# Start of the kernel and first fox blocks: input loads regrouped on one queue, gain columns packed with the transposed input, and split, transpose and constant waits reordered over the first blocks

A Trainium2 kernel in raw Bass, reviewed for correctness before it was run.

## The reference

~~~python
import jax, jax.numpy as jnp
from jax import lax
import numpy as np
D_MODEL = 2048
BATCH = 1
SEQ = 256
DEPTH = 2
N_MIXERS = 2
FOX_HEADS = 16
FOX_HEAD_DIM = D_MODEL // FOX_HEADS
RET_HEADS = 8
RET_QK_DIM = D_MODEL // RET_HEADS
RET_V_DIM = 2 * RET_QK_DIM
D_FF = 4 * D_MODEL
Q_BLOCK = 128
RET_CHUNK = 128
RMS_EPS = 1e-6
ROPE_BASE = 10000.0
N_FOX = (DEPTH + 1) // 2
N_RET = DEPTH // 2
kernel_name = "fox_retnet_hybrid_trunk"
def rmsnorm(x, g):
    x32 = x.astype(jnp.float32)
    y = x32 * lax.rsqrt(jnp.mean(jnp.square(x32), axis=-1, keepdims=True) + RMS_EPS)
    return (y * g.astype(jnp.float32)).astype(x.dtype)
def fox_mixer(h, wq, wk, wv, wf, bf, wo):
    B, S, _ = h.shape
    H, dh = FOX_HEADS, FOX_HEAD_DIM
    def heads(w):
        return (h @ w).reshape(B, S, H, dh).transpose(0, 2, 1, 3).astype(jnp.float32)
    q = heads(wq) * (dh ** -0.5)
    k = heads(wk)
    v = heads(wv)
    log_f = jax.nn.log_sigmoid((h @ wf + bf).astype(jnp.float32))
    c = jnp.cumsum(log_f, axis=1).transpose(0, 2, 1)
    nb = S // Q_BLOCK
    q_blocks = q.reshape(B, H, nb, Q_BLOCK, dh).transpose(2, 0, 1, 3, 4)
    c_blocks = c.reshape(B, H, nb, Q_BLOCK).transpose(2, 0, 1, 3)
    k_pos = jnp.arange(S)
    def one_block(args):
        qi, ci, bi = args
        q_pos = bi * Q_BLOCK + jnp.arange(Q_BLOCK)
        logits = jnp.einsum('bhqd,bhkd->bhqk', qi, k) + ci[..., None] - c[:, :, None, :]
        logits = jnp.where(k_pos[None, :] <= q_pos[:, None], logits, -jnp.inf)
        p = jax.nn.softmax(logits, axis=-1)
        return jnp.einsum('bhqk,bhkd->bhqd', p, v)
    o = lax.map(one_block, (q_blocks, c_blocks, jnp.arange(nb)))
    o = o.transpose(1, 0, 3, 2, 4).reshape(B, S, H * dh)
    return o.astype(h.dtype) @ wo
def rotary(x, pos):
    half = x.shape[-1] // 2
    inv = ROPE_BASE ** (-jnp.arange(half, dtype=jnp.float32) / half)
    ang = pos[:, None] * inv[None, :]
    cos, sin = jnp.cos(ang), jnp.sin(ang)
    x1, x2 = x[..., :half], x[..., half:]
    return jnp.concatenate([x1 * cos - x2 * sin, x1 * sin + x2 * cos], axis=-1)
def retention_mixer(h, wq, wk, wv, wg, gn, wo):
    B, S, _ = h.shape
    H, dk, dv, C = RET_HEADS, RET_QK_DIM, RET_V_DIM, RET_CHUNK
    pos = jnp.arange(S, dtype=jnp.float32)
    q = (h @ wq).reshape(B, S, H, dk).transpose(0, 2, 1, 3).astype(jnp.float32)
    k = (h @ wk).reshape(B, S, H, dk).transpose(0, 2, 1, 3).astype(jnp.float32)
    v = (h @ wv).reshape(B, S, H, dv).transpose(0, 2, 1, 3).astype(jnp.float32)
    q = rotary(q, pos)
    k = rotary(k, pos) * (dk ** -0.5)
    log_gamma = jnp.log1p(-jnp.exp2(-5.0 - jnp.arange(H, dtype=jnp.float32)))
    idx = jnp.arange(C, dtype=jnp.float32)
    diff = idx[:, None] - idx[None, :]
    decay_in = jnp.where(diff >= 0,
                         jnp.exp(log_gamma[:, None, None] * jnp.maximum(diff, 0.0)), 0.0)
    q_decay = jnp.exp(log_gamma[:, None] * (idx + 1.0))[:, :, None]
    k_decay = jnp.exp(log_gamma[:, None] * (C - 1.0 - idx))[:, :, None]
    chunk_decay = jnp.exp(log_gamma * C)[:, None, None]
    nc = S // C
    qc = q.reshape(B, H, nc, C, dk).transpose(2, 0, 1, 3, 4)
    kc = k.reshape(B, H, nc, C, dk).transpose(2, 0, 1, 3, 4)
    vc = v.reshape(B, H, nc, C, dv).transpose(2, 0, 1, 3, 4)
    def step(state, xs):
        qi, ki, vi = xs
        inner = jnp.einsum('bhid,bhjd->bhij', qi, ki) * decay_in
        o = (jnp.einsum('bhij,bhje->bhie', inner, vi)
             + jnp.einsum('bhid,bhde->bhie', qi * q_decay, state))
        state = chunk_decay * state + jnp.einsum('bhjd,bhje->bhde', ki * k_decay, vi)
        return state, o
    state0 = jnp.zeros((B, H, dk, dv), jnp.float32)
    _, o = lax.scan(step, state0, (qc, kc, vc))
    o = o.transpose(1, 0, 3, 2, 4).reshape(B, S, H, dv)
    o = o * lax.rsqrt(jnp.mean(jnp.square(o), axis=-1, keepdims=True) + RMS_EPS)
    o = o.reshape(B, S, H * dv) * gn.astype(jnp.float32)
    gate = jax.nn.silu((h @ wg).astype(jnp.float32))
    return (gate * o).astype(h.dtype) @ wo
def sqrelu_mlp(h, w_up, w_down):
    return jnp.square(jax.nn.relu(h @ w_up)) @ w_down
def setup_inputs(seed: int = 0) -> dict:
    key = jax.random.key(seed)
    ks = jax.random.split(key, 24)
    D = D_MODEL
    def w(k, shape, fan_in):
        return jax.random.normal(k, shape, jnp.float32) * (fan_in ** -0.5)
    def gain(k, shape):
        return 1.0 + 0.05 * jax.random.normal(k, shape, jnp.float32)
    fd = FOX_HEADS * FOX_HEAD_DIM
    rk = RET_HEADS * RET_QK_DIM
    rv = RET_HEADS * RET_V_DIM
    return {
        "x": jax.random.normal(ks[0], (BATCH, SEQ, D), jnp.float32),
        "fox_norm": gain(ks[1], (N_FOX, D)),
        "fox_wq": w(ks[2], (N_FOX, D, fd), D),
        "fox_wk": w(ks[3], (N_FOX, D, fd), D),
        "fox_wv": w(ks[4], (N_FOX, D, fd), D),
        "fox_wf": w(ks[5], (N_FOX, D, FOX_HEADS), D),
        "fox_bf": jax.random.uniform(ks[6], (N_FOX, FOX_HEADS), jnp.float32, 1.0, 5.0),
        "fox_wo": w(ks[7], (N_FOX, fd, D), fd),
        "ret_norm": gain(ks[8], (N_RET, D)),
        "ret_wq": w(ks[9], (N_RET, D, rk), D),
        "ret_wk": w(ks[10], (N_RET, D, rk), D),
        "ret_wv": w(ks[11], (N_RET, D, rv), D),
        "ret_wg": w(ks[12], (N_RET, D, rv), D),
        "ret_gn": gain(ks[13], (N_RET, rv)),
        "ret_wo": w(ks[14], (N_RET, rv, D), rv),
        "mlp_norm": gain(ks[15], (DEPTH, D)),
        "mlp_up": w(ks[16], (DEPTH, D, D_FF), D),
        "mlp_down": w(ks[17], (DEPTH, D_FF, D), D_FF),
        "final_norm": gain(ks[18], (D,)),
    }
def reference(x, fox_norm, fox_wq, fox_wk, fox_wv, fox_wf, fox_bf, fox_wo,
              ret_norm, ret_wq, ret_wk, ret_wv, ret_wg, ret_gn, ret_wo,
              mlp_norm, mlp_up, mlp_down, final_norm):
    h = x
    for layer in range(DEPTH):
        j = layer // N_MIXERS
        if layer % N_MIXERS == 0:
            h = h + fox_mixer(rmsnorm(h, fox_norm[j]), fox_wq[j], fox_wk[j], fox_wv[j],
                              fox_wf[j], fox_bf[j], fox_wo[j])
        else:
            h = h + retention_mixer(rmsnorm(h, ret_norm[j]), ret_wq[j], ret_wk[j], ret_wv[j],
                                    ret_wg[j], ret_gn[j], ret_wo[j])
        h = h + sqrelu_mlp(rmsnorm(h, mlp_norm[layer]), mlp_up[layer], mlp_down[layer])
    return rmsnorm(h, final_norm)
_drawn_inputs = setup_inputs
def setup_inputs(seed=0):
    import zlib
    import numpy as np
    out = dict(_drawn_inputs(seed))
    spreads = {}
    factors = {'ret_gn': 3.155}
    for name, (base, spread) in spreads.items():
        noise = np.random.default_rng([zlib.crc32(name.encode()), seed]).standard_normal(out[name].shape)
        drawn = base * np.exp(spread * noise) if base else spread * noise
        out[name] = __import__('jax').numpy.asarray(drawn.astype(out[name].dtype))
    for name, factor in factors.items():
        out[name] = (out[name] * factor).astype(out[name].dtype)
    return out
~~~

## The kernel before

This version passed the check below.

Parts that the change does not touch are left out, as marked.

~~~python
from contextlib import ExitStack
import concourse.bass as bass
from concourse import mybir
from concourse.alu_op_type import AluOpType as ALU
F32 = mybir.dt.float32
F32R = mybir.dt.float32r
ACT = mybir.ActivationFunctionType
AX_X = mybir.AxisListType.X
P = 128
D = 2048
S = 256
TOKS = S // P
NB = 512
KT = D // P
PER_SLOT = 2
SLOTS = KT // PER_SLOT
SW = PER_SLOT * NB
RAW = 4
QUADS = D // NB
FOX_HEADS, FOX_DIM = 16, 128
HPG = NB // FOX_DIM
GROUPS = FOX_HEADS // HPG
RET_HEADS, RET_QK, RET_V = 8, 256, 512
RET_HALF = RET_HEADS // 2
D_FF = 8192
SUPER = D_FF // D
EPS = 1e-6
MASKED = -3e38
FOX_BLOCKS = GROUPS * 3 + QUADS
MLP_BLOCKS = SUPER * 2 * QUADS
RET_BLOCKS = 2 * (RET_HALF * 3 + QUADS)
WF_COLS = KT * 2 * FOX_HEADS
BLOCKS = FOX_BLOCKS + RET_BLOCKS + 2 * MLP_BLOCKS
PAIRS = MLP_BLOCKS // 2
RING = 6
RING_AT = SLOTS - RING
RING_FIRST = (4, 0)
RAW_MLP = 6
LOADS = 2 * SLOTS
SEVEN = 7
KT_SEVEN = 4
REST = SLOTS - KT_SEVEN // PER_SLOT
# ... lines 43 to 50 left out
MLP_TILES = tiles_before(PAIRS)
MLP_USED = MLP_TILES - 2 * PAIRS
# ... lines 53 to 62 left out
    while t < 0 and i > 0:
        i -= 1
        t += tiles_of(i)
    return (i, t) if t >= 0 else None
C_ID, C_TRI, C_ONE, C_MASK = 0, P, 2 * P, 3 * P
C_COS = C_MASK + 3 * P
C_SIN = C_COS + TOKS * P
C_PICK = C_SIN + TOKS * P
C_END = C_PICK + HPG
XT_PIECES = ((0, 1), (1, 2), (2, 4), (4, 8), (8, 12), (12, 16))
WARM = 5
LO_ROW = 32
C_ROWS = LO_ROW + HPG
class Tally:
    def __init__(self, *names):
        self.base = dict.fromkeys(names, 0)
        self.off = dict.fromkeys(names, 0)
    def __call__(self, name, more=0):
        base, off = self.base[name], self.off[name] + more
        return off if isinstance(base, int) and base == 0 else base + off
    def up(self, name, by=1):
        self.off[name] += by
    def loop(self, eng, n, body, **per_round):
        before, start = dict(self.base), dict(self.off)
        with eng.Fori(0, n) as i:
            for k, d in per_round.items():
                self.base[k] = i * d + before[k]
            body(i)
        moved = {k: self.off[k] - start[k] for k in self.off if self.off[k] != start[k]}
        assert moved == per_round, (moved, per_round)
        for k, d in per_round.items():
            self.base[k] = before[k]
            self.off[k] = start[k] + n * d
def build_trunk(nc, x, x_t, w_stream, gain_t, gains, gn, wf, bf, consts, decay, out):
    with ExitStack() as ctx:
        def sb(name, cols, dt=F32, parts=P):
            return ctx.enter_context(nc.sbuf_tensor(name, [parts, cols], dt))
        def sem(name):
            return ctx.enter_context(nc.semaphore(name))
        def pair(name):
            return [sem(f"{name}{t}") for t in range(TOKS)]
        h = sb("h", TOKS * D)
        xT_hi, xT_lo = sb("xT_hi", TOKS * D, F32R), sb("xT_lo", TOKS * D, F32R)
        aT_hi, aT_lo = sb("aT_hi", TOKS * D, F32R), sb("aT_lo", TOKS * D, F32R)
        raw = sb("raw", RAW * SW)
        w_hi, w_lo = sb("w_hi", SLOTS * SW, F32R), sb("w_lo", SLOTS * SW, F32R)
        const = sb("const", C_END)
        gain = sb("gain", D)
        gain_cols = sb("gain_cols", KT)
        stage = [sb(f"stage{t}", NB) for t in range(TOKS)]
        evac = [sb(f"evac{t}", NB) for t in range(TOKS)]
        wf_split = sb("wf_split", max(WF_COLS + P - 2 * FOX_HEADS, 6 * P), F32R)
        negc = wf_split[0:C_ROWS, 0:3 * P]
        pick = wf_split[0:C_ROWS, 3 * P:3 * P + HPG]
        stat = sb("stat", 160)
        scratch = sb("scratch", 21 * 256)
        log_f_group = sb("log_f_group", TOKS * C_ROWS)
        ident = const[:, C_ID:C_ID + P]
# ... lines 121 to 140 left out
        assert at[0] <= 160
        def cut(start, n):
            return scratch[:, start:start + n]
        kT, qT = cut(0, HPG * S), cut(1024, HPG * S)
        v_fox = [cut(2048 + t * NB, NB) for t in range(TOKS)]
        probs = [cut(3072 + b * 384, 384) for b in range(2)]
        pT = cut(3840, HPG * 384)
        wf_raw = cut(0, KT * FOX_HEADS)
        gate_z, gate_a, gate_e, gate_l, gate_m = (cut(3840 + 32 * n, 32) for n in range(5))
        gate_parts = cut(4096, TOKS * 2 * FOX_HEADS)
        gate_rows = scratch[0:2 * FOX_HEADS, 4352:4352 + S]
        log_f = sb("log_f", TOKS * FOX_HEADS)
        bias_f = cut(4672, FOX_HEADS)
        xT_raw = cut(KT * FOX_HEADS, KT * S)
        qkT = cut(0, 4 * S)
        v_hi, v_lo = ([part[:, (t + 1) * D - NB:(t + 1) * D] for t in range(TOKS)] for part in (aT_hi, aT_lo))
        gate_r = [cut(2048 + t * NB, NB) for t in range(TOKS)]
        inner = cut(3072, 384)
        inner_hi, inner_lo = wf_split[:, 0:3 * P], wf_split[:, 3 * P:6 * P]
        decay_t = cut(3456, 384)
        gn_t = cut(3840, RET_V)
        rot = cut(4352, 4 * S)
        y = raw
# ... lines 164 to 174 left out
        def bank(name):
            return ctx.enter_context(nc.psum_tensor(name, [P, NB], F32))
# ... lines 177 to 181 left out
        hi_made = sem("hi_made")
        lo_made = sem("lo_made")
        w_used = sem("w_used")
        acc_done = pair("acc_done")
        acc_out = pair("acc_out")
        staged = pair("staged")
        tr_done = pair("tr_done")
        tr_hi = pair("tr_hi")
        tr_out = pair("tr_out")
        gain_cols_in = sem("gain_cols_in")
        x_in = pair("x_in")
        xT_in = [sem(f"xT_in{n}") for n in range(len(XT_PIECES))]
        xT_hi_made, xT_made = sem("xT_hi_made"), sem("xT_made")
        half_in, half_hi, half_made = sem("half_in"), sem("half_hi"), sem("half_made")
        warm_set = sem("warm_set")
        gain_in = sem("gain_in")
        ident_in, const_in = sem("ident_in"), sem("const_in")
        wf_in, bias_in = sem("wf_in"), sem("bias_in")
        zeros_set = sem("zeros_set")
# ... lines 201 to 258 left out
        def wait_sum(eng, m, i, tau):
            eng.wait_ge(sum_made, 4 * sevens(m, i) + (TAU1, TAU3, TAU2, TAU4).index(tau) + 1)
        @block.sync
        def _(sp):
            def load_slot(s):
                if s >= RAW:
                    sp.wait_ge(lo_made, s - RAW + 1)
                sp.dma_start(raw[:, s % RAW * SW:(s % RAW + 1) * SW], w_stream[0, s]).then_inc(raw_in[s % RAW], 16)
            def load_xT(piece):
                c = slice(XT_PIECES[piece][0] * S, XT_PIECES[piece][1] * S)
                sp.dma_start(xT_raw[:, c], x_t[:, c]).then_inc(xT_in[piece], 16)
            def load_x(t):
                sp.dma_start(h[:, t * D:(t + 1) * D], x[t * P:(t + 1) * P, :]).then_inc(x_in[t], 16)
            sp.dma_start(raw[:, 0:NB], w_stream[0, 0][:, 0:NB]).then_inc(half_in, 16)
            sp.dma_start(raw[:, NB:SW], w_stream[0, 0][:, NB:SW]).then_inc(raw_in[0], 16)
            load_xT(2)
            for s in range(1, RAW):
                load_slot(s)
                load_xT(s + 2)
            load_slot(4)
            load_slot(5)
            load_x(0)
            load_slot(6)
            load_slot(7)
            sp.dma_start(wf_raw, wf).then_inc(wf_in, 16)
            load_x(1)
            sp.dma_start(const[:, 0:P], consts[:, 0:P]).then_inc(ident_in, 16)
            sp.dma_start(const[:, P:C_END], consts[:, P:C_END]).then_inc(const_in, 16)
            def load_blocks(first, last, before):
                with sp.Fori(first, last) as b:
                    for s in range(SLOTS):
                        sp.wait_ge(lo_made, b * SLOTS + (s - RAW + 1 - before * SLOTS))
                        sp.dma_start(raw[:, s % RAW * SW:(s % RAW + 1) * SW],
                                     w_stream[bass.ds(b, 1), s].rearrange("o p n -> (o p) n")
                                     ).then_inc(raw_in[s % RAW], 16)
            def load_mlp(m, first, blocks):
                for i in range(PAIRS):
                    for load in range(LOADS):
                        n = i * LOADS + load
                        if n < RAW:
                            sp.wait_ge(lo_made, blocks * SLOTS - RAW + n + 1)
                        elif n >= RAW_MLP:
                            b = n - RAW_MLP
                            sp.wait_ge(mlp_lo, tile_count(m, b // LOADS, last_tile_of_load(b // LOADS, b % LOADS)))
                        block, s = block_and_slot(i, load)
                        sp.dma_start(mlp_raw(i, load), w_stream[first + 2 * i + block, s]
                                     ).then_inc(mlp_raw_in[n % RAW_MLP], 16)
            load_blocks(1, FOX_BLOCKS, 0)
            load_mlp(0, FOX_BLOCKS, FOX_BLOCKS)
            b = FOX_BLOCKS + MLP_BLOCKS
            for s in range(SLOTS):
                if s < RAW:
                    n = (PAIRS * LOADS - 1 - s) // RAW_MLP * RAW_MLP + s
                    sp.wait_ge(mlp_lo, tile_count(0, n // LOADS, last_tile_of_load(n // LOADS, n % LOADS)))
                else:
                    sp.wait_ge(lo_made, FOX_BLOCKS * SLOTS + s - RAW + 1)
                sp.dma_start(raw[:, s % RAW * SW:(s % RAW + 1) * SW], w_stream[b, s]).then_inc(raw_in[s % RAW], 16)
            load_blocks(b + 1, b + RET_BLOCKS, MLP_BLOCKS)
            load_mlp(1, b + RET_BLOCKS, FOX_BLOCKS + RET_BLOCKS)
            sp.wait_ge(scaled_dve, 1)
            sp.dma_start(out[0:P, :], y[:, 0:D]).then_inc(stored, 16)
            for n in range(QUADS):
                if n < QUADS // 2:
                    sp.wait_ge(scaled_dve, 2 + n)
                else:
                    sp.wait_ge(scaled_act, n - QUADS // 2 + 1)
                c = slice(n * NB, (n + 1) * NB)
                sp.dma_start(out[P:2 * P, c], y[:, D + n * NB:D + (n + 1) * NB]).then_inc(stored, 16)
            sp.wait_ge(stored, 16 * (1 + QUADS))
        @block.gpsimd
        def _(pool):
            pool.memset(wf_split[:, WF_COLS:].bitcast(F32), 0.0).then_inc(zeros_set, 1)
            pool.memset(log_f_group[:, :], 0.0).then_inc(zeros_set, 1)
            pool.dma_start(bias_f, bf).then_inc(bias_in, 16)
            fox_staged = QUADS
            mlp_staged = SUPER * QUADS + QUADS
            ret_staged = RET_HEADS * 2 + QUADS
            last_use = [0, fox_staged, fox_staged + mlp_staged, fox_staged + mlp_staged + ret_staged]
            def load_gain(n):
                for t in range(TOKS):
                    wait(pool, staged[t], last_use[n])
                pool.dma_start(gain[:, :], gains[n]).then_inc(gain_in, 16)
            pool.wait_ge(lo_made, SLOTS)
            load_gain(0)
            load_gain(1)
            load_gain(2)
            T = Tally("head", "block")
            T.up("block", FOX_BLOCKS)
            pool.wait_ge(mlp_lo, MLP_TILES)
            def head(i):
                wait(pool, inner_made, T("head"))
                wait(pool, gated[1], T("head"))
                pool.dma_start(decay_t, decay[bass.ds(T("head"), 1)].rearrange("o p n -> (o p) n")
                               ).then_inc(table_in, 16)
                pool.dma_start(gn_t, gn[bass.ds(T("head"), 1)].rearrange("o p n -> (o p) n")
                               ).then_inc(table_in, 16)
                pool.wait_ge(table_in, T("head") * 32 + 32)
                for t in range(TOKS):
                    pool.wait_ge(acc_out[t], T("block") + 3)
                    pool.tensor_tensor(gate_r[t], gate_r[t], gn_t, ALU.mult).then_inc(gated[t], 1)
                T.up("head")
                T.up("block", 3)
# ... lines 361 to 366 left out
        def _(pe):
            T = Tally("block", "tr0", "tr1", "staged0", "staged1", "group", "ret_head")
            def product(lhs, tok, first, last, fresh=False):
                hi_t, lo_t = lhs
                for s in range(first, last):
# ... lines 372 to 375 left out
                    if tok == 0:
                        pe.wait_ge(lo_made, T("block") * SLOTS + (s + 1))
                    for kk in range(PER_SLOT):
                        kt = s * PER_SLOT + kk
# ... lines 380 to 466 left out
            def scores(j):
# ... lines 468 to 472 left out
                if j >= 2:
                    pe.wait_ge(score_out, T("group") * HPG + (j - 1))
                ones_at_j = pick[:, j:j + 1].broadcast_to([C_ROWS, P])
                q, k = qT[:, j * S:(j + 1) * S], kT[:, j * S:(j + 1) * S]
# ... lines 477 to 479 left out
            def transpose_probs(j):
                b = mix[j % 2]
                pe.wait_ge(probs_made, T("group") * HPG + (j + 1))
                if j >= 2:
                    pe.wait_ge(pT_out, T("group") * HPG + (j - 1))
                for part in range(3):
                    m = pe.transpose(b[:, part * P:(part + 1) * P], probs[j % 2][:, part * P:(part + 1) * P], ident)
                m.then_inc(pT_done, 1)
            def mix_values(tok, blocks_ago):
                pe.wait_ge(acc_out[tok], T("block", 1 - blocks_ago))
                pe.wait_ge(pT_out, T("group") * HPG)
                wait(pe, tr_out[tok], T(f"tr{tok}"))
                for j in range(HPG):
# ... lines 493 to 530 left out
                product(xT, 1, 7, 8)
                T.up("block")
            def mix_pending():
                mix_values(1, 1)
            for s in range(SLOTS):
                both_of_slot(mix, s)
            T.up("block")
            forget_gate()
            pe.wait_ge(ident_in, 16)
            pe.wait_ge(const_in, 16)
            both_of_slot(acc, 0)
            batch(0, by_act=True, blocks_ago=1)
            both_of_slot(acc, 1)
            k_pending()
            both_of_slot(acc, 2)
            turn_gate()
            both_of_slot(acc, 3)
            product(xT, 0, 4, 8)
            product(xT, 1, 4, 6)
            q_own_and_cum()
            product(xT, 1, 6, 8)
            T.up("block")
            def group_and_k(i):
                run_block(xT, k_pending, q_own_and_cum)
                v_block()
                run_block(xT, mix_pending, k_own)
            v_block()
            run_block(xT, mix_pending, k_own)
# ... lines 559 to 562 left out
            T.loop(pe, QUADS - 1, lambda i: run_block(aT, pending, own),
                   block=1, tr0=1, tr1=1, staged0=1, staged1=1)
            def products(bank, x_hi, x_lo, slot, kk, start=False, stop=False):
                c = slot_cols(slot, kk)
                pe.matmul(bank[:, :], x_hi, w_hi[:, c], start=start, stop=False, skip_group_check=True)
                pe.matmul(bank[:, :], x_hi, w_lo[:, c], start=False, stop=False, skip_group_check=True)
                return pe.matmul(bank[:, :], x_lo, w_hi[:, c], start=False, stop=stop, skip_group_check=True)
            def x_part(lhs, tok, kt):
                c = slice(tok * D + kt * P, tok * D + (kt + 1) * P)
                return lhs[0][:, c], lhs[1][:, c]
# ... lines 573 to 577 left out
            def block_sum(m, i, t, bank, parts, start, stop):
# ... lines 579 to 581 left out
                ins.then_inc(mlp_used, 1)
            def both_tokens(m, i, t, lhs, kt, half, start=(False, False)):
                banks, dones = ((acc[0], acc[1]), (x_done, z_done)) if half == 0 else ((sc[0], sc[1]), (e_done, w_done))
                last = t == last_tile(i, half)
# ... lines 586 to 698 left out
            def first_ret_block():
# ... lines 700 to 704 left out
                pending()
                pe.wait_ge(tr_out[0], T("tr0"))
                product(xT, 0, 6, 8)
                product(xT, 1, 0, 4)
                own()
                product(xT, 1, 4, 6)
                pe.wait_ge(tr_out[1], T("tr1"))
                product(xT, 1, 6, 8)
                T.up("block")
            def ret_half(first, last):
                first()
                T.loop(pe, RET_HALF - 1, ret_head, block=3, tr0=2, tr1=2, staged0=2, staged1=2, ret_head=1)
# ... lines 717 to 728 left out
        def _(act):
            T = Tally("block", "tr0", "tr1", "squared", "group", "ret_head", "norm", "relu")
            def split(first, last, block0=False):
                for s in range(first, last):
                    use = s // RAW + 1
                    if block0:
                        act.wait_ge(raw_in[s % RAW], 16 * use)
                    else:
                        act.wait_ge(raw_in[s % RAW], T("block") * (16 * SLOTS // RAW) + 16 * (SLOTS // RAW + use))
                        if s == SLOTS - 1:
                            act.wait_ge(acc_done[1], T("block", 1))
                        else:
                            act.wait_ge(w_used, T("block") * (SLOTS - 1) + (s + 1))
                    act.activation(w_hi[:, s * SW:(s + 1) * SW], raw[:, s % RAW * SW:(s % RAW + 1) * SW],
                                   ACT.Copy).then_inc(hi_made, 1)
            def batch_hi(tok, dst, quad):
                T.up(f"tr{tok}")
                act.wait_ge(tr_done[tok], T(f"tr{tok}"))
                act.activation(dst[:, bass.ds(quad * NB + tok * D, NB)], tr[tok][:, :],
                               ACT.Copy).then_inc(tr_hi[tok], 1)
            def batch_qk(tok, dst):
                act.wait_ge(tr_done[tok], T(f"tr{tok}", 1))
                act.activation(dst.rearrange("p (j s) -> p j s", j=4)[:, :, tok * P:(tok + 1) * P],
                               tr[tok][:, :].rearrange("p (j s) -> p j s", j=4), ACT.Copy).then_inc(tr_out[tok], 1)
                T.up(f"tr{tok}")
            def acc_to(tok, dst, func, scale):
                act.wait_ge(acc_done[tok], T("block", 1))
                act.activation(dst, acc[tok][:, :], func, scale=scale).then_inc(acc_out[tok], 1)
            def square(tok, quad):
                wait(act, squared, T("squared"))
                act.activation(evac[tok][:, :], h[:, bass.ds(quad * NB + tok * D, NB)], ACT.Square,
                               accum_out=sumsq[:, bass.ds(quad + tok * QUADS, 1)]).then_inc(squared, 1)
                T.up("squared")
            def roots():
                T.up("norm")
                act.wait_ge(mean_made, T("norm"))
                act.activation(root, mean_eps, ACT.Sqrt).then_inc(root_made, 1)
            def factor(t, col):
                return col[:, t:t + 1]
            def x_hi(kt):
                piece = [n for n, (first, end) in enumerate(XT_PIECES) if first <= kt < end][0]
                act.wait_ge(xT_in[piece], 16)
                if kt == 0:
                    act.wait_ge(gain_cols_in, 16)
                act.activation(xT_hi[:, :].rearrange("p (t d) -> p t d", t=TOKS)[:, :, kt * P:(kt + 1) * P],
                               xT_raw[:, kt * S:(kt + 1) * S].rearrange("p (t d) -> p t d", t=TOKS), ACT.Copy,
                               scale=gain_cols[:, kt:kt + 1]).then_inc(xT_hi_made, 1)
            act.dma_start(xT_raw[:, 0:S], x_t[:, 0:S]).then_inc(xT_in[0], 16)
            act.dma_start(gain_cols[:, :], gain_t).then_inc(gain_cols_in, 16)
            act.dma_start(xT_raw[:, S:2 * S], x_t[:, S:2 * S]).then_inc(xT_in[1], 16)
            act.wait_ge(warm_set, 1)
            act.activation(evac[0][:, 0:1], stage[0][:, 0:1], ACT.Copy)
            act.wait_ge(half_in, 16)
            act.activation(w_hi[:, 0:NB], raw[:, 0:NB], ACT.Copy).then_inc(half_hi, 1)
            x_hi(0)
            act.wait_ge(raw_in[0], 16)
            act.activation(w_hi[:, NB:SW], raw[:, NB:SW], ACT.Copy).then_inc(hi_made, 1)
            x_hi(1)
            for s in range(1, SLOTS):
                x_hi(2 * s)
                split(s, s + 1, block0=True)
                x_hi(2 * s + 1)
                if s >= 5:
                    act.wait_ge(x_in[0], 16)
                    square(0, s - 5)
            act.wait_ge(wf_in, 16)
            act.activation(wf_split[:, 0:WF_COLS].rearrange("p (k c h) -> p k c h", k=KT, c=2)[:, :, 0, :],
                           wf_raw.rearrange("p (k h) -> p k h", k=KT), ACT.Copy).then_inc(wf_hi_made, 1)
            square(0, 3)
            act.wait_ge(x_in[1], 16)
            for n in range(QUADS):
                split(n, n + 1)
                square(1, n)
            roots()
            def proj(scale, dst):
                acc_to(0, stage[0][:, :], ACT.Copy, factor(0, scale))
                split(0, 2)
                batch_qk(0, dst)
                split(2, 6)
                acc_to(1, stage[1][:, :], ACT.Copy, factor(1, scale))
                split(6, 8)
                T.up("block")
                batch_qk(1, dst)
            def exponentials(j):
                act.wait_ge(score_out, T("group") * HPG + (j + 1))
                b, p = 2 * (j % 2), probs[j % 2]
                act.activation(p[:, 0:P], p[:, 0:P], ACT.Exp, bias=row_max[:, b:b + 1],
                               accum_out=row_sum[:, b:b + 1])
                act.activation(p[:, P:3 * P], p[:, P:3 * P], ACT.Exp, bias=row_max[:, b + 1:b + 2],
                               accum_out=row_sum[:, b + 1:b + 2]).then_inc(exp_made, 1)
            def probs_T(j):
                act.wait_ge(pT_done, T("group") * HPG + (j + 1))
                act.activation(pT[:, j * 384:(j + 1) * 384], mix[j % 2][:, 0:384], ACT.Copy).then_inc(pT_out, 1)
            def q_and_v(g):
                proj(rstd_q, qT)
                exponentials(0)
                exponentials(1)
                probs_T(0)
                acc_to(0, v_fox[0], ACT.Copy, factor(0, rstd))
                exponentials(2)
                probs_T(1)
                exponentials(3)
                split(0, 1)
                probs_T(2)
                split(1, 3)
                probs_T(3)
                split(3, 4)
                batch_hi(0, aT_hi, g)
                split(4, 7)
                acc_to(1, v_fox[1], ACT.Copy, factor(1, rstd))
                split(7, 8)
                T.up("block")
                T.up("group")
                batch_hi(1, aT_hi, g)
            def group_and_k(g):
                q_and_v(g)
                proj(rstd, kT)
            act.wait_ge(norm_made, 1)
            for t in range(TOKS):
                act.wait_ge(acc_done[t], 1)
                act.activation(stage[t][:, :], mix[t][:, :], ACT.Copy, scale=factor(t, rstd)).then_inc(acc_out[t], 1)
            split(4, 5)
            batch_qk(0, kT)
            split(5, 7)
            batch_qk(1, kT)
            split(7, 8)
            T.up("block")
            act.wait_ge(gate_zed, 1)
            act.activation(gate_e, gate_a, ACT.Exp, scale=-1.0).then_inc(gate_exp, 1)
            act.wait_ge(gate_exp, 1)
            act.activation(gate_l, gate_e, ACT.Ln, bias=1.0).then_inc(gate_ln, 1)
            T.loop(act, GROUPS - 1, group_and_k, block=3, tr0=3, tr1=3, group=1)
            q_and_v(GROUPS - 1)
            def add_block(n, normed=False, batches=False, feeds=True):
                if normed:
                    act.wait_ge(acc_out[0], T("block", 1))
                    square(0, n)
                if feeds:
                    split(0, 2)
                if batches:
                    batch_hi(0, xT_hi, n)
# ... lines 870 to 879 left out
            def adds_before_mlp():
                add_block(0, normed=True, batches=True)
                act.activation(full1, tr[1][:, :], ACT.Copy).then_inc(full_out, 1)
                T.loop(act, QUADS - 2, lambda n: add_block(n + 1, normed=True, batches=True),
                       block=1, tr0=1, tr1=1, squared=2)
            def hi(m, i, t):
# ... lines 886 to 897 left out
                act.activation(w_hi[:, slot * SW:(slot + 1) * SW], mlp_raw(i, load_of(i, t)),
                               ACT.Copy).then_inc(mlp_hi, 1)
            def s_high(m, count, up):
                act.wait_ge(s_made, m * (SUPER + 1) + count)
                act.activation(w_hi[:, s_cols(up)], s_full, ACT.Copy).then_inc(s_hi, 1)
            def squared_relu(tok, done, bank, out, count):
                act.wait_ge(done, count)
                act.activation(evac[tok][:, :], bank[:, :], ACT.Relu).then_inc(out, 1)
                act.wait_ge(out, count)
                act.activation(stage[tok][:, :], evac[tok][:, :], ACT.Square).then_inc(staged[tok], 1)
            def squared_relu_of_sum(tok, out, count):
                act.wait_ge(out, count)
                T.up("relu")
                act.activation(evac[tok][:, :], evac[tok][:, :], ACT.Relu).then_inc(relu_made, 1)
                act.wait_ge(relu_made, T("relu"))
                act.activation(stage[tok][:, :], evac[tok][:, :], ACT.Square).then_inc(staged[tok], 1)
            def square_of_h(tok, quad, out, count):
                act.wait_ge(out, count)
# ... lines 916 to 1099 left out
        def _(dve):
            T = Tally("block", "hi0", "hi1", "step", "norm", "mixer_norm", "group", "ret_head", "full", "folded")
            def step(ins):
                ins.then_inc(dve_step, 1)
                T.up("step")
                dve.wait_ge(dve_step, T("step"))
            def split(first, last, block0=False):
                for s in range(first, last):
                    dve.wait_ge(hi_made, s + 1 if block0 else T("block") * SLOTS + (SLOTS + s + 1))
                    c = slice(s * SW, (s + 1) * SW)
                    dve.tensor_tensor(w_lo[:, c], raw[:, s % RAW * SW:(s % RAW + 1) * SW],
                                      w_hi[:, c].bitcast(F32), ALU.subtract).then_inc(lo_made, 1)
            def batch_lo(tok, dst_hi, dst_lo, quad):
                T.up(f"hi{tok}")
# ... lines 1114 to 1126 left out
            def norm_for_mixer():
# ... lines 1128 to 1130 left out
                step(dve.reciprocal(rstd, root))
                dve.tensor_scalar(rstd_q, rstd, FOX_DIM ** -0.5, None, ALU.mult).then_inc(norm_made, 1)
            def norm_for_mlp():
                mean_squares()
                step(dve.reciprocal(inv_ms, mean_eps))
            def x_lo(kt):
                dve.wait_ge(xT_hi_made, kt + 1)
                in_toks = lambda part: part.rearrange("p (t d) -> p t d", t=TOKS)
                hi_cols, lo_cols = (in_toks(x[:, :])[:, :, kt * P:(kt + 1) * P] for x in (xT_hi, xT_lo))
                dve.scalar_tensor_tensor(lo_cols, in_toks(xT_raw[:, kt * S:(kt + 1) * S]), gain_cols[:, kt:kt + 1],
                                         hi_cols.bitcast(F32), ALU.mult, ALU.subtract).then_inc(xT_made, 1)
            dve.memset(stage[0][:, 0:S], 0.0).then_inc(warm_set, 1)
            dve.wait_ge(half_hi, 1)
            dve.tensor_tensor(w_lo[:, 0:NB], raw[:, 0:NB], w_hi[:, 0:NB].bitcast(F32),
                              ALU.subtract).then_inc(half_made, 1)
            x_lo(0)
            dve.wait_ge(hi_made, 1)
            dve.tensor_tensor(w_lo[:, NB:SW], raw[:, NB:SW], w_hi[:, NB:SW].bitcast(F32),
                              ALU.subtract).then_inc(lo_made, 1)
            x_lo(1)
            for s in range(1, SLOTS):
                x_lo(2 * s)
                split(s, s + 1, block0=True)
                x_lo(2 * s + 1)
            dve.wait_ge(wf_hi_made, 1)
            wf_hi, wf_lo = (wf_split[:, 0:WF_COLS].rearrange("p (k c h) -> p k c h", k=KT, c=2)[:, :, c, :]
                            for c in range(2))
            dve.tensor_tensor(wf_lo, wf_raw.rearrange("p (k h) -> p k h", k=KT), wf_hi.bitcast(F32),
                              ALU.subtract).then_inc(wf_made, 1)
            split(0, 4)
            norm_for_mixer()
            def masked(j):
                head = T("group") * HPG
                b, p, s_bank = 2 * (j % 2), probs[j % 2], sc[j % 2]
                dve.wait_ge(score_done, head + (j + 1))
                if j >= 2:
                    dve.wait_ge(pT_done, head + (j - 1))
                dve.scalar_tensor_tensor(p[:, 0:P], s_bank[:, 0:P], c_group[:, j:j + 1], mask[:, 0:P],
                                         ALU.add, ALU.add)
                step(dve.scalar_tensor_tensor(p[:, P:3 * P], s_bank[:, P:3 * P], c_group[:, HPG + j:HPG + j + 1],
                                              mask[:, P:3 * P], ALU.add, ALU.add))
# ... lines 1172 to 1174 left out
            def normalised(j):
                b, p = 2 * (j % 2), probs[j % 2]
                dve.wait_ge(exp_made, T("group") * HPG + (j + 1))
                step(dve.reciprocal(row_inv[:, b:b + 2], row_sum[:, b:b + 2]))
                dve.tensor_scalar(p[:, 0:P], p[:, 0:P], row_inv[:, b:b + 1], None, ALU.mult)
# ... lines 1180 to 1184 left out
            def gate_rows_out():
                dve.wait_ge(gate_done, 1)
                dve.tensor_copy(gate_rows, sc[1][0:2 * FOX_HEADS, 0:S]).then_inc(gate_out, 1)
            def log_sigmoid():
                dve.wait_ge(gate_turned, 1)
                dve.wait_ge(bias_in, 16)
                dve.wait_ge(norm_made, 1)
                step(dve.tensor_copy(gate_parts, sc[0][:, 0:TOKS * 2 * FOX_HEADS]))
# ... lines 1193 to 1202 left out
                step(dve.tensor_tensor(log_f[:, :], gate_m, gate_l, ALU.subtract))
            def q_and_v(g):
                f_group = log_f_group[:, :].rearrange("p (t r) -> p t r", t=TOKS)
                f = log_f[:, :].rearrange("p (t h) -> p t h", t=TOKS)[:, :, bass.ds(g * HPG, HPG)]
                dve.tensor_copy(f_group[:, :, 0:HPG], f)
                dve.tensor_copy(f_group[:, :, LO_ROW:C_ROWS], f).then_inc(cum_src, 1)
                split(0, 4)
                dve.wait_ge(cum_done, T("group", 1))
                dve.tensor_copy(c_group, sc[0][:, 0:TOKS * HPG])
                dve.tensor_scalar(negc[:, P:3 * P], sc[0][0:C_ROWS, P:3 * P], -1.0, None, ALU.mult)
# ... lines 1213 to 1216 left out
                dve.scalar_tensor_tensor(negc[low, 0:P], sc[0][low, P:2 * P], -1.0, negc[low, 0:P].bitcast(F32),
                                         ALU.mult, ALU.subtract).then_inc(cum_out, 1)
                dve.wait_ge(cum_out, T("group", 1))
                split(4, 8)
                T.up("block")
# ... lines 1222 to 1613 left out
def kernel(x, fox_norm, fox_wq, fox_wk, fox_wv, fox_wf, fox_bf, fox_wo, ret_norm, ret_wq, ret_wk, ret_wv,
           ret_wg, ret_gn, ret_wo, mlp_norm, mlp_up, mlp_down, final_norm):
    import numpy as np
    import concourse.bacc as bacc
    from concourse.bass_utils import run_bass_kernel_spmd
    a = np.asarray
    rows = lambda v: np.broadcast_to(a(v)[..., None, :], a(v).shape[:-1] + (P, a(v).shape[-1]))
    table, decay = shape_constants()
    arrays = {
        "x": np.ascontiguousarray(a(x)[0]),
        "x_t": np.ascontiguousarray(a(x)[0].T.reshape(KT, P, S).transpose(1, 0, 2).reshape(P, KT * S)),
        "w_stream": weight_stream(
            a(fox_wk)[0], a(fox_wq)[0], a(fox_wv)[0], a(fox_wo)[0], a(ret_wq)[0], a(ret_wk)[0], a(ret_wv)[0],
            a(ret_wg)[0], a(ret_wo)[0], a(mlp_up), a(mlp_down)),
        "gain_t": np.ascontiguousarray(a(fox_norm)[0].reshape(KT, P).T),
        "gains": np.ascontiguousarray(np.stack([
            rows(mlp_norm)[0], rows(ret_norm)[0], rows(mlp_norm)[1], rows(final_norm)])),
        "gn": np.ascontiguousarray(rows(a(ret_gn)[0].reshape(RET_HEADS, RET_V))),
        "wf": np.ascontiguousarray(a(fox_wf)[0].reshape(KT, P, FOX_HEADS).transpose(1, 0, 2).reshape(P, -1)),
        "bf": np.ascontiguousarray(rows(fox_bf)[0]),
        "consts": table,
        "decay": decay,
    }
    nc = bacc.Bacc("TRN2", target_bir_lowering=False, num_devices=1)
    ins = [nc.dram_tensor(f"in_{n}", v.shape, F32, kind="ExternalInput").ap() for n, v in arrays.items()]
    out = nc.dram_tensor("out", (S, D), F32, kind="ExternalOutput").ap()
# ... lines 1640 to 1643 left out
~~~

## The change

The change shortens the start of the trunk. The fox gain columns travel in front of the transposed input in one DMA, all early loads go through the sync queue in order of need, and bias, identity and the constant table move behind the first weight slots. Block 1's loads and group 0 of the scalar engine's loop are unrolled. ScalarE, VectorE and TensorE can then split weights, form the row statistics and run products while norms and transposes are still pending.

~~~diff
--- before.py
+++ after.py
@@ -68,9 +68,9 @@
 C_COS = C_MASK + 3 * P
 C_SIN = C_COS + TOKS * P
 C_PICK = C_SIN + TOKS * P
 C_END = C_PICK + HPG
-XT_PIECES = ((0, 1), (1, 2), (2, 4), (4, 8), (8, 12), (12, 16))
+XT_PIECES = ((0, 2), (2, 4), (4, 8), (8, 12), (12, 16))
 WARM = 5
 LO_ROW = 32
 C_ROWS = LO_ROW + HPG
 class Tally:
@@ -92,9 +92,9 @@
         assert moved == per_round, (moved, per_round)
         for k, d in per_round.items():
             self.base[k] = before[k]
             self.off[k] = start[k] + n * d
-def build_trunk(nc, x, x_t, w_stream, gain_t, gains, gn, wf, bf, consts, decay, out):
+def build_trunk(nc, x, x_t, w_stream, gains, gn, wf, bf, consts, decay, out):
     with ExitStack() as ctx:
         def sb(name, cols, dt=F32, parts=P):
             return ctx.enter_context(nc.sbuf_tensor(name, [parts, cols], dt))
         def sem(name):
@@ -107,9 +107,8 @@
         raw = sb("raw", RAW * SW)
         w_hi, w_lo = sb("w_hi", SLOTS * SW, F32R), sb("w_lo", SLOTS * SW, F32R)
         const = sb("const", C_END)
         gain = sb("gain", D)
-        gain_cols = sb("gain_cols", KT)
         stage = [sb(f"stage{t}", NB) for t in range(TOKS)]
         evac = [sb(f"evac{t}", NB) for t in range(TOKS)]
         wf_split = sb("wf_split", max(WF_COLS + P - 2 * FOX_HEADS, 6 * P), F32R)
         negc = wf_split[0:C_ROWS, 0:3 * P]
@@ -150,9 +149,10 @@
         gate_parts = cut(4096, TOKS * 2 * FOX_HEADS)
         gate_rows = scratch[0:2 * FOX_HEADS, 4352:4352 + S]
         log_f = sb("log_f", TOKS * FOX_HEADS)
         bias_f = cut(4672, FOX_HEADS)
-        xT_raw = cut(KT * FOX_HEADS, KT * S)
+        gain_cols = cut(KT * FOX_HEADS, KT)
+        xT_raw = cut(KT * FOX_HEADS + KT, KT * S)
         qkT = cut(0, 4 * S)
         v_hi, v_lo = ([part[:, (t + 1) * D - NB:(t + 1) * D] for t in range(TOKS)] for part in (aT_hi, aT_lo))
         gate_r = [cut(2048 + t * NB, NB) for t in range(TOKS)]
         inner = cut(3072, 384)
@@ -187,9 +187,8 @@
         staged = pair("staged")
         tr_done = pair("tr_done")
         tr_hi = pair("tr_hi")
         tr_out = pair("tr_out")
-        gain_cols_in = sem("gain_cols_in")
         x_in = pair("x_in")
         xT_in = [sem(f"xT_in{n}") for n in range(len(XT_PIECES))]
         xT_hi_made, xT_made = sem("xT_hi_made"), sem("xT_made")
         half_in, half_hi, half_made = sem("half_in"), sem("half_hi"), sem("half_made")
@@ -264,26 +263,35 @@
                 if s >= RAW:
                     sp.wait_ge(lo_made, s - RAW + 1)
                 sp.dma_start(raw[:, s % RAW * SW:(s % RAW + 1) * SW], w_stream[0, s]).then_inc(raw_in[s % RAW], 16)
             def load_xT(piece):
-                c = slice(XT_PIECES[piece][0] * S, XT_PIECES[piece][1] * S)
-                sp.dma_start(xT_raw[:, c], x_t[:, c]).then_inc(xT_in[piece], 16)
+                first, end = XT_PIECES[piece]
+                c = slice(KT + first * S if piece else 0, KT + end * S)
+                at = KT * FOX_HEADS
+                sp.dma_start(scratch[:, at + c.start:at + c.stop], x_t[:, c]).then_inc(xT_in[piece], 16)
             def load_x(t):
                 sp.dma_start(h[:, t * D:(t + 1) * D], x[t * P:(t + 1) * P, :]).then_inc(x_in[t], 16)
+            load_xT(0)
             sp.dma_start(raw[:, 0:NB], w_stream[0, 0][:, 0:NB]).then_inc(half_in, 16)
             sp.dma_start(raw[:, NB:SW], w_stream[0, 0][:, NB:SW]).then_inc(raw_in[0], 16)
-            load_xT(2)
+            load_xT(1)
             for s in range(1, RAW):
                 load_slot(s)
-                load_xT(s + 2)
+                load_xT(s + 1)
             load_slot(4)
             load_slot(5)
             load_x(0)
             load_slot(6)
             load_slot(7)
+            load_x(1)
             sp.dma_start(wf_raw, wf).then_inc(wf_in, 16)
-            load_x(1)
-            sp.dma_start(const[:, 0:P], consts[:, 0:P]).then_inc(ident_in, 16)
+            for s in range(SLOTS):
+                sp.wait_ge(lo_made, SLOTS + s - RAW + 1)
+                sp.dma_start(raw[:, s % RAW * SW:(s % RAW + 1) * SW], w_stream[1, s]).then_inc(raw_in[s % RAW], 16)
+                if s == 0:
+                    sp.dma_start(bias_f, bf).then_inc(bias_in, 16)
+                if s == 1:
+                    sp.dma_start(const[:, 0:P], consts[:, 0:P]).then_inc(ident_in, 16)
             sp.dma_start(const[:, P:C_END], consts[:, P:C_END]).then_inc(const_in, 16)
             def load_blocks(first, last, before):
                 with sp.Fori(first, last) as b:
                     for s in range(SLOTS):
@@ -302,9 +310,9 @@
                             sp.wait_ge(mlp_lo, tile_count(m, b // LOADS, last_tile_of_load(b // LOADS, b % LOADS)))
                         block, s = block_and_slot(i, load)
                         sp.dma_start(mlp_raw(i, load), w_stream[first + 2 * i + block, s]
                                      ).then_inc(mlp_raw_in[n % RAW_MLP], 16)
-            load_blocks(1, FOX_BLOCKS, 0)
+            load_blocks(2, FOX_BLOCKS, 0)
             load_mlp(0, FOX_BLOCKS, FOX_BLOCKS)
             b = FOX_BLOCKS + MLP_BLOCKS
             for s in range(SLOTS):
                 if s < RAW:
@@ -328,9 +336,8 @@
         @block.gpsimd
         def _(pool):
             pool.memset(wf_split[:, WF_COLS:].bitcast(F32), 0.0).then_inc(zeros_set, 1)
             pool.memset(log_f_group[:, :], 0.0).then_inc(zeros_set, 1)
-            pool.dma_start(bias_f, bf).then_inc(bias_in, 16)
             fox_staged = QUADS
             mlp_staged = SUPER * QUADS + QUADS
             ret_staged = RET_HEADS * 2 + QUADS
             last_use = [0, fox_staged, fox_staged + mlp_staged, fox_staged + mlp_staged + ret_staged]
@@ -536,17 +543,17 @@
                 both_of_slot(mix, s)
             T.up("block")
             forget_gate()
             pe.wait_ge(ident_in, 16)
-            pe.wait_ge(const_in, 16)
             both_of_slot(acc, 0)
+            both_of_slot(acc, 1)
             batch(0, by_act=True, blocks_ago=1)
-            both_of_slot(acc, 1)
+            both_of_slot(acc, 2)
             k_pending()
-            both_of_slot(acc, 2)
             turn_gate()
             both_of_slot(acc, 3)
             product(xT, 0, 4, 8)
+            pe.wait_ge(const_in, 16)
             product(xT, 1, 4, 6)
             q_own_and_cum()
             product(xT, 1, 6, 8)
             T.up("block")
@@ -767,24 +774,19 @@
                 return col[:, t:t + 1]
             def x_hi(kt):
                 piece = [n for n, (first, end) in enumerate(XT_PIECES) if first <= kt < end][0]
                 act.wait_ge(xT_in[piece], 16)
-                if kt == 0:
-                    act.wait_ge(gain_cols_in, 16)
                 act.activation(xT_hi[:, :].rearrange("p (t d) -> p t d", t=TOKS)[:, :, kt * P:(kt + 1) * P],
                                xT_raw[:, kt * S:(kt + 1) * S].rearrange("p (t d) -> p t d", t=TOKS), ACT.Copy,
                                scale=gain_cols[:, kt:kt + 1]).then_inc(xT_hi_made, 1)
-            act.dma_start(xT_raw[:, 0:S], x_t[:, 0:S]).then_inc(xT_in[0], 16)
-            act.dma_start(gain_cols[:, :], gain_t).then_inc(gain_cols_in, 16)
-            act.dma_start(xT_raw[:, S:2 * S], x_t[:, S:2 * S]).then_inc(xT_in[1], 16)
             act.wait_ge(warm_set, 1)
             act.activation(evac[0][:, 0:1], stage[0][:, 0:1], ACT.Copy)
+            x_hi(0)
             act.wait_ge(half_in, 16)
             act.activation(w_hi[:, 0:NB], raw[:, 0:NB], ACT.Copy).then_inc(half_hi, 1)
-            x_hi(0)
+            x_hi(1)
             act.wait_ge(raw_in[0], 16)
             act.activation(w_hi[:, NB:SW], raw[:, NB:SW], ACT.Copy).then_inc(hi_made, 1)
-            x_hi(1)
             for s in range(1, SLOTS):
                 x_hi(2 * s)
                 split(s, s + 1, block0=True)
                 x_hi(2 * s + 1)
@@ -795,12 +797,16 @@
             act.activation(wf_split[:, 0:WF_COLS].rearrange("p (k c h) -> p k c h", k=KT, c=2)[:, :, 0, :],
                            wf_raw.rearrange("p (k h) -> p k h", k=KT), ACT.Copy).then_inc(wf_hi_made, 1)
             square(0, 3)
             act.wait_ge(x_in[1], 16)
-            for n in range(QUADS):
-                split(n, n + 1)
-                square(1, n)
+            split(0, 1)
+            square(1, 0)
+            square(1, 1)
+            split(1, 2)
+            square(1, 2)
+            square(1, 3)
             roots()
+            split(2, 4)
             def proj(scale, dst):
                 acc_to(0, stage[0][:, :], ACT.Copy, factor(0, scale))
                 split(0, 2)
                 batch_qk(0, dst)
@@ -818,10 +824,9 @@
                                accum_out=row_sum[:, b + 1:b + 2]).then_inc(exp_made, 1)
             def probs_T(j):
                 act.wait_ge(pT_done, T("group") * HPG + (j + 1))
                 act.activation(pT[:, j * 384:(j + 1) * 384], mix[j % 2][:, 0:384], ACT.Copy).then_inc(pT_out, 1)
-            def q_and_v(g):
-                proj(rstd_q, qT)
+            def attend(g):
                 exponentials(0)
                 exponentials(1)
                 probs_T(0)
                 acc_to(0, v_fox[0], ACT.Copy, factor(0, rstd))
@@ -839,8 +844,11 @@
                 split(7, 8)
                 T.up("block")
                 T.up("group")
                 batch_hi(1, aT_hi, g)
+            def q_and_v(g):
+                proj(rstd_q, qT)
+                attend(g)
             def group_and_k(g):
                 q_and_v(g)
                 proj(rstd, kT)
             act.wait_ge(norm_made, 1)
@@ -856,9 +864,19 @@
             act.wait_ge(gate_zed, 1)
             act.activation(gate_e, gate_a, ACT.Exp, scale=-1.0).then_inc(gate_exp, 1)
             act.wait_ge(gate_exp, 1)
             act.activation(gate_l, gate_e, ACT.Ln, bias=1.0).then_inc(gate_ln, 1)
-            T.loop(act, GROUPS - 1, group_and_k, block=3, tr0=3, tr1=3, group=1)
+            split(0, 4)
+            acc_to(0, stage[0][:, :], ACT.Copy, factor(0, rstd_q))
+            batch_qk(0, qT)
+            split(4, 6)
+            acc_to(1, stage[1][:, :], ACT.Copy, factor(1, rstd_q))
+            split(6, 8)
+            T.up("block")
+            batch_qk(1, qT)
+            attend(0)
+            proj(rstd, kT)
+            T.loop(act, GROUPS - 2, lambda g: group_and_k(g + 1), block=3, tr0=3, tr1=3, group=1)
             q_and_v(GROUPS - 1)
             def add_block(n, normed=False, batches=False, feeds=True):
                 if normed:
                     act.wait_ge(acc_out[0], T("block", 1))
@@ -1139,16 +1157,16 @@
                 hi_cols, lo_cols = (in_toks(x[:, :])[:, :, kt * P:(kt + 1) * P] for x in (xT_hi, xT_lo))
                 dve.scalar_tensor_tensor(lo_cols, in_toks(xT_raw[:, kt * S:(kt + 1) * S]), gain_cols[:, kt:kt + 1],
                                          hi_cols.bitcast(F32), ALU.mult, ALU.subtract).then_inc(xT_made, 1)
             dve.memset(stage[0][:, 0:S], 0.0).then_inc(warm_set, 1)
+            x_lo(0)
             dve.wait_ge(half_hi, 1)
             dve.tensor_tensor(w_lo[:, 0:NB], raw[:, 0:NB], w_hi[:, 0:NB].bitcast(F32),
                               ALU.subtract).then_inc(half_made, 1)
-            x_lo(0)
+            x_lo(1)
             dve.wait_ge(hi_made, 1)
             dve.tensor_tensor(w_lo[:, NB:SW], raw[:, NB:SW], w_hi[:, NB:SW].bitcast(F32),
                               ALU.subtract).then_inc(lo_made, 1)
-            x_lo(1)
             for s in range(1, SLOTS):
                 x_lo(2 * s)
                 split(s, s + 1, block0=True)
                 x_lo(2 * s + 1)
@@ -1156,10 +1174,11 @@
             wf_hi, wf_lo = (wf_split[:, 0:WF_COLS].rearrange("p (k c h) -> p k c h", k=KT, c=2)[:, :, c, :]
                             for c in range(2))
             dve.tensor_tensor(wf_lo, wf_raw.rearrange("p (k h) -> p k h", k=KT), wf_hi.bitcast(F32),
                               ALU.subtract).then_inc(wf_made, 1)
-            split(0, 4)
+            split(0, 2)
             norm_for_mixer()
+            split(2, 4)
             def masked(j):
                 head = T("group") * HPG
                 b, p, s_bank = 2 * (j % 2), probs[j % 2], sc[j % 2]
                 dve.wait_ge(score_done, head + (j + 1))
@@ -1620,13 +1639,13 @@
     rows = lambda v: np.broadcast_to(a(v)[..., None, :], a(v).shape[:-1] + (P, a(v).shape[-1]))
     table, decay = shape_constants()
     arrays = {
         "x": np.ascontiguousarray(a(x)[0]),
-        "x_t": np.ascontiguousarray(a(x)[0].T.reshape(KT, P, S).transpose(1, 0, 2).reshape(P, KT * S)),
+        "x_t": np.concatenate([a(fox_norm)[0].reshape(KT, P).T,
+                               a(x)[0].T.reshape(KT, P, S).transpose(1, 0, 2).reshape(P, KT * S)], axis=1),
         "w_stream": weight_stream(
             a(fox_wk)[0], a(fox_wq)[0], a(fox_wv)[0], a(fox_wo)[0], a(ret_wq)[0], a(ret_wk)[0], a(ret_wv)[0],
             a(ret_wg)[0], a(ret_wo)[0], a(mlp_up), a(mlp_down)),
-        "gain_t": np.ascontiguousarray(a(fox_norm)[0].reshape(KT, P).T),
         "gains": np.ascontiguousarray(np.stack([
             rows(mlp_norm)[0], rows(ret_norm)[0], rows(mlp_norm)[1], rows(final_norm)])),
         "gn": np.ascontiguousarray(rows(a(ret_gn)[0].reshape(RET_HEADS, RET_V))),
         "wf": np.ascontiguousarray(a(fox_wf)[0].reshape(KT, P, FOX_HEADS).transpose(1, 0, 2).reshape(P, -1)),
~~~

## The check

The check is the build for the chip, then a run in the instruction-level simulator with its race detector on. The run must end, and the outputs must be finite and agree with the reference within bounds. The ways it can end:

A. it passes
B. a data race: two accesses to the same memory (SBUF, PSUM or DRAM) that nothing orders, a PSUM bank conflict among them
C. a semaphore race: a wait that different increments can meet, or an increment or clear that is not ordered with a wait and can change what the wait sees
D. deadlock or hang: instructions wait on each other for ever, whether the build finds the cycle, the simulator stops, or the run times out
E. NaN or inf turns up in an output or on the way
F. wrong values: finite, but they differ from the reference by more than the check allows
G. a read of memory that was never written or still holds another tile's data, or an access out of bounds
H. the build refuses the kernel: no space, an operand or instruction that the hardware rules do not allow, or a check of the builder such as low-precision accumulation
I. the chip stops the program with an error

## The review, before the run

**Scratch layout.** `gain_cols` is now columns 256–271 and `xT_raw` 272–4367.
- `wf_raw` (0–255) and `bias_f` (4672–4687) stay clear.
- A new overlap is `gate_rows` (4352–4607, partitions 0–31) with the last 16 columns of kt 15. ScalarE's read is ordered by `xT_hi_made`. VectorE's read signals `xT_made`, which block 0's products must consume before TensorE raises `gate_done`, and `gate_rows_out` waits on that.
- `kT` (0–1023) overwrites the gains. ScalarE first waits `norm_made` and `tr_done`, both after every `x_lo`.

**Packed load.**
- Piece 0 copies `x_t[:, 0:528]` to 256–783. Piece 1 starts at 528 and lands at 784 = 272 + 2·256. The pieces tile exactly.
- Five pieces use five semaphores, issued as 0, 1, then `s + 1` = 2, 3, 4.
- The gains arrive with piece 0, which `x_hi(0)` waits for. VectorE inherits this through `xT_hi_made`.
- The host columns are `fox_norm.reshape(KT, P).T`, as before. The new argument order of `build_trunk` matches `arrays`.

**First slot.** ScalarE runs x_hi 0, half, x_hi 1, half. VectorE runs the matching order. The counts still rise in kt and slot order, and there is no cycle.

**Block 1 loads.**
- `sp.wait_ge(lo_made, SLOTS + s - RAW + 1)` is the old formula at b = 1, and the loop now starts at 2.
- `raw_in[0]` reaches 32 after block 0 and 48 at block 1 slot 0, which matches 16·(2+1).

**Deadlock over norm and split.**
- ScalarE supplies slots 0 and 1 and the four squares before `roots()`. VectorE does `split(0, 2)`, then the norm, then `split(2, 4)`.
- TensorE needs `lo_made` 10 before `batch(0)` and 11 before `k_pending`. Neither depends on a later TensorE step.
- The constant table is issued after `lo_made` reaches 12, which needs block 1 slots 0–3 and the norm that VectorE runs ahead of slot 2. TensorE wants it after the token-0 product, so it can arrive.
- Identity needs only `lo_made` 6, and the bias only 5.

**Unrolled group 0 on ScalarE.**
- `split(0, 4)` for block 2 waits `w_used` 8 to 11, met by block 1's four `both_of_slot` calls. Its raw loads need `lo_made` 13–16, from block 1's own slots.
- Then `acc_to(0)` needs `acc_done[0]` 2, and TensorE's q transpose comes after that product. `split(4, 6)` needs `w_used` 12 and 13, raised before `q_own_and_cum`.
- Tallies: block 1+3+6+2 = 12, formerly 1+9+2. `tr0` and `tr1` are also 12, and group is 1+2+1 = 4. The loop body still moves 3, 3, 3, 1, and `g + 1` has the same form as `add_block(n + 1)`.

**Other buffers.**
- `squared` is still raised in the same order, and back-to-back squares into `evac[1]` wait on it.
- `stage[0]` is rewritten only after `acc_done[0]` reaches 2, which follows the earlier transpose in TensorE order.
- PSUM banks are unchanged. Moving `both_of_slot(acc, 1)` ahead of `batch(0)` only reorders TensorE work.
- `bias_in` still gets one increment of 16, and VectorE waits for it.
- Arithmetic is unchanged, and SBUF and semaphore use fall.

**Least trusted place.** `pe.wait_ge(const_in, 16)` now comes after `turn_gate()`, so `gate_turned` no longer implies that the constant table has landed.
- The cumulative-sum matmuls follow the wait. VectorE's `mask` reads follow `score_done`, so both are safe.
- The copy that fills `pick` from the `C_PICK` columns is not shown. It is safe if it waits `const_in` itself or follows `cum_done`. If it relied on `gate_turned`, it becomes a race with the load.
- The visible body of `gate_rows_out` contains no such read. The elided part of `log_sigmoid` has about the length its gate arithmetic needs. An explicit wait is more likely, since this code waits directly on other loads such as `bias_in`.

Chances: A 0.74, B 0.12, C 0.01, D 0.04, E 0.02, F 0.03, G 0.02, H 0.02, I 0.00.

Forecast: A

## The result

The version passed the check.

## An earlier try

An earlier version of this change read memory that it had not written, or went out of bounds:

~~~text
RuntimeError: Attempt to read data for sbuf tensor aT_hi (id: 9) accessed memory that's uninitialized
~~~

From that version to this one:

~~~diff
--- before.py
+++ after.py
@@ -869,19 +869,19 @@
             acc_to(0, stage[0][:, :], ACT.Copy, factor(0, rstd_q))
             batch_qk(0, qT)
             split(4, 6)
             acc_to(1, stage[1][:, :], ACT.Copy, factor(1, rstd_q))
             split(6, 8)
             T.up("block")
             batch_qk(1, qT)
             attend(0)
             proj(rstd, kT)
-            T.loop(act, GROUPS - 2, group_and_k, block=3, tr0=3, tr1=3, group=1)
+            T.loop(act, GROUPS - 2, lambda g: group_and_k(g + 1), block=3, tr0=3, tr1=3, group=1)
             q_and_v(GROUPS - 1)
             def add_block(n, normed=False, batches=False, feeds=True):
                 if normed:
                     act.wait_ge(acc_out[0], T("block", 1))
                     square(0, n)
                 if feeds:
                     split(0, 2)
                 if batches:
                     batch_hi(0, xT_hi, n)
~~~

## Which parts matter

Each of these was run through the same check:

- the change without its part at lines 306 to 549 (from `load_blocks(1, FOX_BLOCKS, 0)`) of the kernel before: failed with a data race ("RaceCondition: Single-core race (core 0) / WRITE(scratch) without proper synchronization with prior op WRITE(scratch) that updates bias_in to 16, but this WRITE only waited on bias_in >= 0. Both are SDMA packets (numbered per (queue, engine) ring, over the whole run, in the order their producers registered them): prior is packets on SWDGE queue 0 (qPoolDynamic) engines 0,1,2,3,4,5,6,7,8,9,10,11,12,13,14,15 (#0 on engine 0); current is packets on HWDGE queue of SP (qSPDynamicHW) engines 0,1,2,3,4,5,6,7,8,9,10,11,12,13,14,15 (#18 on engine 0): different DM")

## Why

The pass rests on each reordered access still having a single writer and a wait in front of its reader. Two places are decided by runs. The others rest on the code and the pass of the race detector.

**Group index after unrolling (decided by the earlier try).** `Tally.loop` runs `eng.Fori(0, n)`, so its index starts at 0. `GROUPS` is 16 / 4 = 4.
- ScalarE now does group 0 in `attend(0)`, two loop trips, then `q_and_v(GROUPS - 1)`. With `lambda g: group_and_k(g + 1)` the `batch_hi(…, aT_hi, g)` calls cover quads 0, 1, 2, 3.
- Passing `group_and_k` directly gave quads 0, 0, 1, 3. On the first trip quad 0 is written again while quad 1 is still unwritten, and none of these calls writes quad 2.
- That version stopped at a read of uninitialised `aT_hi`. The tallies of `block`, `tr0`, `tr1` and `group` are the same in both versions, so the assertion in `Tally.loop` could not notice. Which reader stopped is not shown; VectorE's `batch_lo` is likely, but its body is left out.

**The bias load (decided by the left-out part).** SP now issues `sp.dma_start(bias_f, bf).then_inc(bias_in, 16)` at s = 0, so Pool's copy had to go. With the part at lines 306 to 549 left out, both remained, and the check reported two unordered writes of `scratch`, one from SWDGE queue 0 and one from the SP queue. That part also covers `load_blocks(2, …)` and TensorE's reorder; the run stopped at the bias, so it says nothing about those two.

**Block 1's loads.** SP now unrolls block 1, so the loop must start at 2. A start at 1 would load block 1 again and shift every later `raw_in` count (not run on its own).

**Norm and split.** VectorE runs `split(0, 2)`, then `norm_for_mixer()`, then `split(2, 4)`. ScalarE runs the splits of slots 0 and 1, the squares, `roots()`, then `split(2, 4)`. The two orders match.
- Had VectorE kept `split(0, 4)` in front of the norm, it would wait there for `hi_made` 11.
- ScalarE raises 11 only after `roots()`, which waits `mean_made`, and that comes from VectorE's norm (the line that raises it is left out), later in VectorE's order. Neither could move (not run).

**Early split in group 0.** ScalarE's new `split(0, 4)`, ahead of `acc_to(0, …)`, waits `w_used` 8 to 11. It can be met early because TensorE runs block 1's slots 0 to 3 as `both_of_slot` before finishing token 0.

**Scratch.** `xT_raw` moved from 256–4351 to 272–4367 and now shares columns 4352–4367 with `gate_rows`. `gate_rows_out` waits `gate_done`, which TensorE raises after block 0's products. `x_lo` waits `xT_hi_made`, so both readers of the last piece come first. The lines with the products' own waits are left out; the pass agrees with this chain.

**Constant table.** `pe.wait_ge(const_in, 16)` now stands after the token-0 product. SP issues the table after `lo_made` 12, which needs block 1's slots 0 to 3 and the norm that VectorE runs ahead of slot 2. In the printed lines neither waits for TensorE's work after that wait, so no cycle is visible. The fill of `pick` is left out. The pass shows it is ordered in the run that was made, not which wait orders it.

## On a chip

The check shows order and values in the simulator, not the shorter start that the regrouped loads are meant to give; no timing is shown. The DMA page of the Trainium skill warns that two DMAs in flight on one semaphore can satisfy a wait early. In the loads of blocks 0 and 1 each piece of the transposed input has its own semaphore, and each reload of a raw slot waits on `lo_made`, so those loads avoid that.

## The review in hindsight

The forecast was right. Much of its argument was the pairing of ScalarE's and VectorE's new order around the norm, together with the counts for `lo_made`, `raw_in` and `w_used` over the first blocks.

Two places that the runs prove fragile got little weight. The review accepted the loop index because "`g + 1` has the same form as `add_block(n + 1)`". It did not list the quads that `batch_hi` writes, and that index is where the earlier try failed. The tallies it did count are blind to this slip. On the bias it checked "one increment of 16", which is correct, but did not say that Pool's removal also keeps `bias_f` to one writer.

The place it trusted least, the fill of `pick`, turned out ordered. Those lines are left out, so keeping some doubt there was reasonable.

## What to carry to other kernels

When the first trip of a loop is unrolled, list the indices that the unrolled part, the loop and the tail write, and check that together they cover the buffer once. Matching semaphore counts do not show this: the earlier try had the same counts and left part of `aT_hi` unwritten. When a load moves to another queue, check that the old issue is gone, because two DMAs into one buffer, even with the same data, are unordered unless the second is issued after a wait for the first one's completion.
